# A change to a kernel

A Trainium2 kernel in raw Bass. Each change is traced through the code before it is run; then its result is given, and at the end why.

## The inputs

From the reference program:

~~~python
D_MODEL = 1024
BATCH = 1
SEQ = 1024
DEPTH = 1
DEC_BATCH = 8
DEC_SEQ = 1
PAST_LEN = 8192
PAGE_SIZE = 128
D_MIX = D_MODEL
C_A = D_MIX // 2
C_B = D_MIX - C_A
HEAD_A = 64
H_A = C_A // HEAD_A
LORA_DECAY = 32
LORA_AAA = 32
LORA_GATE = 96
N_SHIFT = 3 * C_A + LORA_DECAY + LORA_AAA + LORA_GATE
N_IN = N_SHIFT + 2 * C_B
SPLIT_A = (C_A, 2 * C_A, 3 * C_A, 3 * C_A + LORA_DECAY, 3 * C_A + LORA_DECAY + LORA_AAA)
CONV_W = 4
LRU_BLOCKS = 8
LRU_BW = C_B // LRU_BLOCKS
LRU_C = 8.0
N_GROUPS = 4
EXP_PER_GROUP = 4
N_EXPERTS = N_GROUPS * EXP_PER_GROUP
TOP_K = 2
D_EXPERT = 256
ALPHA = (2 * DEPTH) ** 0.25
BETA = (8 * DEPTH) ** -0.25
LN_EPS = 1e-5
GN_EPS = 64e-5
kernel_name = "hymba_rwkv7_rglru_hmoe_deepnorm_step"
~~~

The reference program's inputs, by name, type and shape:

~~~text
x_prompt: float32 [1, 1024, 1024]
x_sample: float32 [8, 1, 1024]
c_prompt: float32 [1, 1024]
c_sample: float32 [8, 1024]
state_wkv: float32 [1, 8, 8, 64, 64]
state_shift: float32 [1, 8, 1024]
state_conv: float32 [1, 8, 3, 512]
state_lru: float32 [1, 8, 512]
w_ada: float32 [1, 1024, 6144]
b_ada: float32 [1, 6144]
w_in: float32 [1, 1024, 2720]
mu_shift: float32 [1, 1696]
w0: float32 [1, 512]
w_decay_up: float32 [1, 32, 512]
a0: float32 [1, 512]
w_a_up: float32 [1, 32, 512]
w_g_up: float32 [1, 96, 512]
k_k: float32 [1, 512]
k_a: float32 [1, 512]
r_k: float32 [1, 8, 64]
lnx_gain: float32 [1, 512]
lnx_bias: float32 [1, 512]
conv_w: float32 [1, 4, 512]
conv_b: float32 [1, 512]
w_rgate: float32 [1, 8, 64, 64]
b_rgate: float32 [1, 512]
w_igate: float32 [1, 8, 64, 64]
b_igate: float32 [1, 512]
lru_lambda: float32 [1, 512]
w_out: float32 [1, 1024, 1024]
ln1_gain: float32 [1, 1024]
ln1_bias: float32 [1, 1024]
w_router_group: float32 [1, 1024, 4]
b_router_group: float32 [1, 4]
w_router_expert: float32 [1, 1024, 16]
b_router_expert: float32 [1, 16]
w_exp_gate: float32 [1, 16, 1024, 256]
w_exp_up: float32 [1, 16, 1024, 256]
w_exp_down: float32 [1, 16, 256, 1024]
ln2_gain: float32 [1, 1024]
ln2_bias: float32 [1, 1024]
~~~

## The kernel

This version passes the check below. Parts that the changes do not touch are left out, as marked.

~~~python
from contextlib import ExitStack
import numpy as np
import concourse.bass as bass
from concourse import mybir
ALU = mybir.AluOpType
ACT = mybir.ActivationFunctionType
F32 = mybir.dt.float32
I32 = mybir.dt.int32
U32 = mybir.dt.uint32
AX_X = mybir.AxisListType.X
P = 128
D_MODEL = 1024
KC = D_MODEL // P
SEQ = 1024
DEC = 8
NTOK = SEQ + DEC
NCOL = NTOK + DEC
NJ = 4
HEAD = 64
CHUNK = 64
HALF = 512
GRP = 256
PAD = 3
NEXP = 16
DEXP = 256
ALPHA = 2 ** 0.25
DECAY = float(np.exp(-0.5))
# ... lines 28 to 31 left out
STEPS = 32
# ... lines 33 to 36 left out
ARENA = 53000
class Signal:
    def __init__(self, ctx, nc, name):
        self.sem = ctx.enter_context(nc.semaphore(name))
        self.n = 0
    def on(self, ins, k=1):
        ins.then_inc(self.sem, k)
        self.n += k
def build(nc, x_all, c_t, shift_t, wkv0, conv0, lru0, state_conv, w_ada, b_ada, w_in, w_lo, prm, mu_lo,
# ... lines 46 to 51 left out
    slot_scr = nc.dram_tensor("slot_scr", (STEPS * P, D_MODEL), F32, kind="Internal").ap()
    with ExitStack() as ctx:
        def sb(name, shape, stack=ctx):
            return stack.enter_context(nc.sbuf_tensor(name, shape, F32))
        def sem(name):
            return ctx.enter_context(nc.semaphore(name))
        ps = ctx.enter_context(nc.psum_tensor("ps", [P, 8, 512], F32))
        arena = ctx.enter_context(nc.sbuf_tensor("arena", [P, ARENA], F32))
        at = [0]
        def take(n):
            at[0] += n
            assert at[0] <= ARENA
            return arena[:, at[0] - n:at[0]]
        def v3(ap, a):
            return ap.rearrange("p (a b) -> p a b", a=a)
        hT = v3(take(KC * NCOL), KC)
        yT_at = at[0]
        yT = v3(take(KC * NTOK), KC)
        modT = v3(take(48 * 9), 48)
        ident = take(P)
        blk_ones = take(P)
        blk_mean = take(P)
        ones = take(P)
        mask_dt = v3(take(2 * P), 2)
        mask_ak = v3(take(2 * P), 2)
        mask_d = take(P)
        mask_e = take(P)
        before = take(P)
# ... lines 80 to 85 stand in the diff
        der = v3(take(12 * NJ), 12)
        mu_wa = take(1)[0:64]
# ... lines 88 to 90 left out
        S = v3(take(2 * P), 2)
        sfin = v3(take(NJ * P), NJ)
        lru_last = v3(take(NJ * 9), NJ)
# ... lines 94 to 97 left out
        psm = take(3 * NJ * DEC).rearrange("p (q j b) -> p q j b", q=3, j=NJ)
        pgs = v3(take(NJ * DEC), NJ)
        pxs = v3(take(NJ * DEC), NJ)
        base = at[0]
# ... lines 102 to 122 left out
        win_out = sem("win_out")
# ... lines 124 to 139 left out
        state_out = sem("state_out")
# ... lines 141 to 158 left out
        h2_ready = sem("h2_ready")
        h2_stored = [sem(f"h2_stored{i}") for i in range(2)]
# ... lines 161 to 168 left out
        rank_mm = sem("rank_mm")
        hot_ready = sem("hot_ready")
        hot_used = sem("hot_used")
# ... lines 172 to 174 left out
        ld_xg = [sem(f"ld_xg{i}") for i in range(2)]
# ... lines 176 to 185 left out
        ld_yg = [sem(f"ld_yg{i}") for i in range(2)]
        yg_used = sem("yg_used")
        y_ready = sem("y_ready")
        y_first = sem("y_first")
# ... lines 190 to 192 left out
        chain_v = Signal(ctx, nc, "chain_v")
        chain_a = Signal(ctx, nc, "chain_a")
        chain_p = Signal(ctx, nc, "chain_p")
        pk, pr, pv, prec = (take(PAD + NCOL) for _ in range(4))
# ... lines 197 to 203 left out
        reset = take(HALF)
        work = take(18 * HALF)
        tmp, Y = work[:, 0:HALF], work[:, HALF:2 * HALF]
        kept, ARs = [], []
# ... lines 208 to 214 left out
        lru_bufs = [gbuf[5 * n:5 * n + 5] for n in range(2)]
        prep_bufs = [gbuf[10 + 6 * n:16 + 6 * n] for n in range(2)]
# ... lines 217 to 222 left out
                def take(n):
                    nonlocal o
                    o += n
                    return grpb[:, o - n:o]
# ... lines 227 to 246 left out
            def bank(self, i):
                return ps[:, self.b + i, :]
        grp = [Grp(0), Grp(1)]
# ... lines 250 to 257 left out
        lgt = v3(take(9 * 20), 9)
        rt_a = [v3(take(9 * 4), 9) for _ in range(8)]
        rt_s = [take(9) for _ in range(8)]
        pos1, pos2, pp1, pp2, psn = (take(9) for _ in range(5))
        posu = v3(take(18).bitcast(U32), 2)
        e1 = v3(take(9 * NEXP), 9)
        e2 = v3(take(9 * NEXP), 9)
        asg = v3(take(9 * NEXP), 9)
        rank = v3(take(9 * NEXP), 9)
        carry = v3(take(10 * NEXP), 10)
# ... lines 268 to 284 left out
        SN = NJ * DEC
# ... lines 286 to 294 left out
        s_lru0 = take(SN).rearrange("p (j b) -> p j b", j=NJ)
        mod_rows_sb = take(4 * P)[0:9 * KC]
# ... lines 297 to 303 stand in the diff
        exdn = [v3(arena[:, 2048 * b:2048 * (b + 1)], 2) for b in range(2)]
        xg = v3(take(2 * D_MODEL), 2)
        xgt = [v3(take(D_MODEL), KC) for _ in range(2)]
        sil = take(DEXP)
# ... lines 308 to 319 stand in the diff
        D_W0, D_A0, D_OKA, D_RG, D_IG, D_ML, D_NML, D_TMP = range(8)
        def dcol(q, j):
            return der[:, q, j:j + 1]
        @block.sync
        def _(sp):
            sp.dma_start(cs, c_t).then_inc(ld_cs, 16)
            for dst, src in ((par, prm), (mu_wa, mu_lo[0:64]), (mu_gd, mu_lo[64:160]), (bada, b_ada),
                             (wa_up, w_wa_up), (g_up, w_g_up)):
                sp.dma_start(dst, src).then_inc(ld_const, 16)
# ... lines 329 to 385 left out
            def load_expert(s, b, gu_used=None, dn_used=None):
# ... lines 387 to 393 left out
                sp.dma_start(exdn[b].rearrange("p c d -> p (c d)"),
                             w_dn[bass.ds(ex, 1)].rearrange("a p n -> (a p) n")).then_inc(ld_dn[b], 16)
            sp.wait_ge(hot_ready, 1)
# ... lines 397 to 401 left out
            for i, (r0, rt) in enumerate(TILES):
                sp.wait_ge(y_ready, i + 1)
                sp.dma_start(y_all[r0:r0 + rt, :], fz[i][0:rt]).then_inc(y_stored, 16)
            sp.wait_ge(y_stored, 16 * 9)
        @block.gpsimd
        def _(pool):
            def link(ins):
                chain_p.on(ins)
                pool.wait_ge(chain_p.sem, chain_p.n)
# ... lines 411 to 422 left out
            for n in range(2):
                for dst, src in ((rg, w_rg), (ig, w_ig)):
                    r0 = slice(64 * n, 64 * n + 64)
                    pool.dma_start(dst[r0, :, r0], src[:, r0, :].rearrange("j c d -> c j d")).then_inc(ld_samp, 16)
            link(G.memset(ones, 1.0))
            link(G.memset(eps[:, 1:2], GN_EPS))
            G.memset(eps[:, 0:1], LN_EPS).then_inc(consts_ready, 1)
# ... lines 430 to 448 left out
            select(before, [[1, P]], ALU.is_gt, 0, -1)
            link(G.iota(iota_p, [[1, P]], base=0, channel_multiplier=0, allow_small_or_imprecise_dtypes=True))
# ... lines 451 to 456 stand in the diff
            pool.wait_ge(ht_dve, 9)
            pool.wait_ge(ht_act, 8)
            pool.dma_start(shift_o, hT[:, :, SEQ - 1:NTOK]).then_inc(outs, 16)
            pool.dma_start(convs_o, state_conv[:, 1:3, :]).then_inc(outs, 16)
            for j in range(NJ):
                pool.wait_ge(win_out, 6 + 15 * j + 9)
                pool.dma_start(conv_o[j], prec[:, PAD + SEQ - 3:PAD + NTOK]).then_inc(outs, 16)
# ... lines 464 to 468 left out
            pool.dma_start(wkvp_o.rearrange("j p v -> p j v"), sfin).then_inc(outs, 16)
# ... lines 470 to 473 left out
            for n, q in enumerate((0, 1, 2, 4, 5)):
                src = flat[q].rearrange("(r k) -> r k", k=HEAD).unsqueeze(1).to_broadcast([64, 2, HEAD])
                pool.dma_start(s_row[:, n, :], src).then_inc(HV["s_rows"], 16)
            pool.dma_start(s_vr, flat[3].rearrange("(r k) -> r k", k=32)).then_inc(HV["s_rows"], 16)
            def modulate(i):
                rt = TILES[i][1]
                src = rowb if i < 8 else rows_s
# ... lines 481 to 486 left out
                G.tensor_tensor(n2[0:rt, i % 2, :], n2[0:rt, i % 2, :], src[0:rt, 2, :], ALU.add).then_inc(h2_ready, 1)
# ... lines 488 to 499 left out
            pool.dma_start(lru_o, lru_last).then_inc(outs, 16)
            modulate(8)
            for b in range(2):
                pool.wait_ge(h2_stored[b], 16 * (5 - b))
            pool.wait_ge(route_ready, 1)
            def gather(s, b):
                pool.indirect_dma_start(xg[:, b, :], None, h2_scr,
                                        bass.IndirectOffsetOnAxis(perm[:, s:s + 1], 0)).then_inc(ld_xg[b], 16)
# ... lines 508 to 511 left out
            for b in range(2):
                pool.wait_ge(slot_stored[b], 16 * (STEPS // 2))
            def finish(i):
                rt = TILES[i][1]
                pool.wait_ge(y_normed, i + 1)
# ... lines 517 to 530 stand in the diff
        def _(pe):
            bank = [ps[:, i, :] for i in range(8)]
            pe.wait_ge(silu_ready, 1)
            def mod_mms(n, bank_):
                pe.wait_ge(ld_ada[n % 2], 16 * (n // 2 + 1))
                for m in range(2):
                    for k in range(KC):
                        mm = T.matmul(ps[:, bank_, 16 * m:16 * m + 9], ada[n % 2][:, k, P * m:P * m + P],
                                      csg[:, k, :], start=(k == 0), stop=(k == KC - 1))
                mm.then_inc(mod_mm, 1)
# ... lines 541 to 556 left out
            def project(n, lhs, rows, beside=None):
                for c, (c0, w) in enumerate(COLS):
                    if n:
                        pe.wait_ge(win_out, 3 * (n - 1) + c + 1)
# ... lines 561 to 563 left out
                    mm.then_inc(win_mm, 1)
# ... lines 565 to 761 left out
            def out_half(i, n):
# ... lines 763 to 768 left out
                mm.then_inc(wo_mm, 1)
            def turn_h2(i):
# ... lines 771 to 780 left out
                mm.then_inc(h2_turned, 1)
                pe.wait_ge(h2t_out, i + 1)
                for k in range(KC):
                    mm = T.matmul(ps[0:rt, 6, 20 * i:20 * i + 20], h2t[:, k, 0:rt], wrt[:, k, :],
                                  start=(k == 0), stop=(k == KC - 1))
                mm.then_inc(router_mm, 1)
# ... lines 787 to 794 left out
            for q in range(6):
                mm = T.transpose(bank[6 + q // 4][0:SN, P * (q % 4):P * (q % 4) + P], s_vflat[:, SN * q:SN * q + SN], ident)
            mm.then_inc(SAMP["s_turn"][0], 1)
            out_half(0, 1)
            for i in range(1, 9):
                if i == 4:
                    pe.wait_ge(HV["s_yrow"], 16)
                    T.transpose(bank[7][:, 0:SN], s_yrow, ident[0:SN, 0:SN]).then_inc(SAMP["s_yturn"][0], 1)
# ... lines 803 to 813 left out
                out_half(i, 1)
# ... lines 815 to 825 stand in the diff
                    mm = T.transpose(ps[:, k // 4, P * (k % 4):P * (k % 4) + P], xg[:, b, P * k:P * k + P], ident)
                mm.then_inc(xg_turned, 1)
            def gate_up(s, b):
                for k in range(KC):
                    mm = T.matmul(ps[:, 2 + b, :], xgt[b][:, k, :], exgu[b][:, k, :], start=(k == 0), stop=(k == KC - 1))
                mm.then_inc(gu_mm, 1)
            def turn_hidden(s, b):
                for c in range(2):
                    mm = T.transpose(ps[:, 4 + b, P * c:P * c + P], hid[:, b, P * c:P * c + P], ident)
                mm.then_inc(hid_turned, 1)
            def down(s, b):
                for n in range(2):
                    for c in range(2):
                        mm = T.matmul(ps[:, 6 + n, :], hidt[b][:, c, :], exdn[b][:, c, 512 * n:512 * n + 512],
                                      start=(c == 0), stop=(c == 1))
                mm.then_inc(dn_mm, 1)
            pe.wait_ge(route_ready, 1)
            pe.wait_ge(ld_xg[0], 16)
# ... lines 844 to 847 left out
            pe.wait_ge(ld_xg[1], 16)
# ... lines 849 to 851 left out
            def step(s, i, b, more):
# ... lines 853 to 860 left out
                if more:
                    pe.wait_ge(ld_xg[1 - b], 16 * i + 16 * (1 + b))
# ... lines 863 to 871 left out
            pe.wait_ge(hidt_out, STEPS)
            pe.wait_ge(ys_out, STEPS - 1)
            pe.wait_ge(ld_dn[1], 16 * (STEPS // 2))
            down(STEPS, 1)
        @block.scalar
        def _(act):
            def link(ins):
                chain_a.on(ins)
                act.wait_ge(chain_a.sem, chain_a.n)
# ... lines 881 to 1025 left out
            def h2t_copy(i):
# ... lines 1027 to 1033 left out
                last.then_inc(h2t_out, 1)
# ... lines 1035 to 1083 left out
            act_step(STEPS - 2, 0, True)
            act_step(STEPS - 1, 1, False)
# ... lines 1086 to 1093 stand in the diff
                A.activation(fz[i][0:rt], fz[i][0:rt], ACT.Identity, scale=y_rs[0:rt, i % 2, 0:1],
                             bias=y_rs[0:rt, i % 2, 1:2]).then_inc(y_normed, 1)
            w1 = rt_s[5]
# ... lines 1097 to 1104 left out
            normalise(8)
        @block.vector
# ... lines 1107 to 1112 stand in the diff
                dve.wait_ge(s_, n)
            TT, TS, STT = V.tensor_tensor, V.tensor_scalar, V.scalar_tensor_tensor
            dve.wait_ge(par_tanh, 1)
            link(STT(out=csg, in0=csg, scalar=1.0, in1=cs, op0=ALU.add, op1=ALU.mult))
# ... lines 1117 to 1133 left out
            def mod_rows(n):
                dve.wait_ge(mod_mm, n + 1)
                src = ps[:, n, 0:32].rearrange("p (m b) -> p m b", m=2)[:, :, 0:9]
                TT(modT[:, 2 * n:2 * n + 2, :], src, bada[:, 2 * n:2 * n + 2].unsqueeze(2).to_broadcast([P, 2, 9]),
                   ALU.add).then_inc(mod_out, 1)
            def ht_tile(i):
# ... lines 1140 to 1145 left out
                else:
                    for b_ in range(2):
                        src = ps[:, 2 * (i % 4) + b_, :].rearrange("p (k t) -> p k t", k=4)[:, :, 0:DEC]
                        dst = hT[:, 4 * b_:4 * b_ + 4, SEQ:NTOK]
                        link(TT(dst, src, modT[:, 8 + 4 * b_:12 + 4 * b_, 1:9], ALU.mult))
                        last = TT(dst, dst, modT[:, 4 * b_:4 * b_ + 4, 1:9], ALU.add)
                last.then_inc(ht_dve, 1)
            for i, (r0, rt) in enumerate(TILES):
                dve.wait_ge(ld_x[i // 3], 16 * 3)
                x_ = xn[i][0:rt]
# ... lines 1156 to 1164 left out
            def shift(b_, o, n, mu, rows=P):
                link(TT(tmp[0:rows, 0:n], b_[:, o - 1:o - 1 + n], b_[:, o:o + n], ALU.subtract))
                return STT(out=b_[:, o:o + n], in0=tmp[0:rows, 0:n], scalar=mu, in1=b_[:, o:o + n],
                           op0=ALU.mult, op1=ALU.add)
            S0, S1 = PAD + SEQ, PAD + NTOK
            dve.wait_ge(win_out, 6)
            for b_, mu, rows in ((pwa, mu_wa, 64), (pgd, mu_gd, 96)):
# ... lines 1172 to 1174 left out
                link(STT(out=b_[:, S0:S1], in0=tmp[0:rows, 0:DEC], scalar=mu, in1=b_[:, S0:S1], op0=ALU.mult,
                         op1=ALU.add))
            V.memset(rs, 0.0).then_inc(lora_shifted, 1)
            dve.wait_ge(lora_tanh, 2)
# ... lines 1179 to 1189 stand in the diff
                    return chunks(eP)[:, :, CHUNK - 1:CHUNK].to_broadcast([P, HALF // CHUNK, CHUNK])
# ... lines 1191 to 1274 stand in the diff
                    n1 = it + 1
                    AR0, AR1, bb, k2, Bh, Kh, eP, rkp = kept[hf]
                    def banks2(g, b_, w):
                        return ps[:, 4 * g + b_:4 * g + b_ + 2, 0:w]
                    def four(m):
                        return m.unsqueeze(1).to_broadcast([P, 4, P])
                    def v4(ap):
                        return ap.rearrange("p h a t -> p (h a) t")
                    for g in range(2):
# ... lines 1284 to 1353 stand in the diff
            dve.wait_ge(row_mm, 1)
            V.tensor_copy(mod_rows_sb, ps[0:9 * KC, 0, :]).then_inc(row_out, 1)
# ... lines 1356 to 1433 left out
            for i, (r0, rt) in enumerate(TILES):
# ... lines 1435 to 1441 left out
                z_ = x_ = x1[0:rt, i, :]
# ... lines 1443 to 1451 left out
                if i >= 2:
                    dve.wait_ge(h2_turned, i - 1)
                    dve.wait_ge(h2_stored[i % 2], 16 * (i // 2))
# ... lines 1455 to 1458 left out
            link(TT(lgt[:, 0:8, :], lg_ps[:, 0:8, :], brt.unsqueeze(1).to_broadcast([P, 8, 20]), ALU.add))
            link(TT(lgt[0:DEC, 8, :], lg_ps[0:DEC, 8, :], brt[0:DEC], ALU.add))
# ... lines 1461 to 1470 stand in the diff
            link(V.tensor_reduce(gmax, gl, AX_X, ALU.max))
            done(TT(e_, gl, b4(gmax), ALU.subtract), lg_ready, 1)
            link(TT(eq, gl, b4(gmax), ALU.is_equal))
            first_of_max(oh, eq, left)
# ... lines 1475 to 1488 stand in the diff
            link(TS(t4, f1, -1e30, None, ALU.mult))
            link(TT(el, el, t4, ALU.add))
            link(V.tensor_reduce(w1, el, AX_X, ALU.max))
# ... lines 1492 to 1495 left out
            link(TS(w1, ee, 1.0, None, ALU.add))
            link(V.reciprocal(w1, w1))
            link(TT(w1, w1, pg, ALU.mult))
# ... lines 1499 to 1513 stand in the diff
                    iota_t[:, 0:9].unsqueeze(1).to_broadcast([P, NEXP, 9]), ALU.is_gt))
            link(V.tensor_reduce(ntile, full, AX_X, ALU.add))
            link(V.tensor_tensor_scan(tend, ones[:, 0:NEXP], ntile, 0.0, ALU.mult, ALU.add))
# ... lines 1517 to 1543 stand in the diff
                dve.wait_ge(silu_out, s + 1)
# ... lines 1545 to 1564 left out
            def scales(i):
# ... lines 1566 to 1569 left out
                y_ = y_rs[0:rt, i % 2]
                link(V.reciprocal(y_[:, 0:1], sd[0:rt]))
                done(TS(y_[:, 1:2], mv[0:rt, 0:1], y_[:, 0:1], -1.0, ALU.mult, ALU.mult), y_scale, i + 1)
            for i, (r0, rt) in enumerate(TILES):
# ... lines 1574 to 1580 stand in the diff
                if i:
                    scales(i - 1)
                moments(z_, rt, var_ready, 27 + i + 1)
            scales(8)
def kernel(x_prompt, x_sample, c_prompt, c_sample, state_wkv, state_shift, state_conv, state_lru,
# ... lines 1586 to 1602 left out
    mu = np.asarray(mu_shift)[0]
# ... lines 1604 to 1658 left out
~~~

## The check

Each version is built for the chip and then run in the instruction-level simulator with its race detector on. The run must end, and the outputs must be finite and agree with the reference within bounds. A version can fail by a data race, a semaphore race, a deadlock, NaN or inf, wrong values, a read of memory that it has not written, or a refusal by the build. The simulator fills memory that was never written with NaN and refuses most reads of bytes that still belong to an earlier tile.

## Change 1, to the kernel above

~~~diff
--- before.py
+++ after.py
@@ -80,6 +80,8 @@
         iota_p = take(P)
         iota_s = take(STEPS)
         iota_t = take(STEPS + 1)
+        falling = take(4)
+        diff_s = take(DEC)
         tok_id = take(9)
         valid = take(9)
         par = v3(take(NPRM * NJ), NPRM)
@@ -297,7 +299,10 @@
         at[0] = late
         ge = take(9 * (STEPS + 1)).rearrange("p (i s) -> p i s", i=9)
         wt = take(2 * 9 * STEPS).rearrange("p (a i s) -> p a i s", a=2, i=9)
-        uu = v3(take(4 * P), 4)
+        ge2 = take(9 * (STEPS + 1)).rearrange("p (i s) -> p i s", i=9)
+        psn2 = take(9)
+        pick = take(9 * NEXP)
+        uu = v3(take(9 * P), 9)
         tcmp = v3(take(STEPS * NEXP), STEPS)
         at[0] = late
         exgu = [v3(arena[:, yT_at + 4096 * b:yT_at + 4096 * (b + 1)], KC) for b in range(2)]
@@ -308,12 +313,13 @@
         hid = v3(take(2 * DEXP), 2)
         hidt = [v3(take(DEXP), 2) for _ in range(2)]
         ys = v3(take(2 * D_MODEL), 2)
-        yg = [v3(arena[:, 4096 + 2048 * b:4096 + 2048 * (b + 1)], 2) for b in range(2)]
+        yg = [v3(arena[:, 2048 * b:2048 * (b + 1)], 2) for b in range(4)]
         fz = [arena[:, yT_at + D_MODEL * i:yT_at + D_MODEL * (i + 1)] for i in range(8)] + [xg[:, 0, :]]
         y_rs = take(4).rearrange("p (b x) -> p b x", b=2)
         block = ctx.enter_context(nc.Block())
         V, A, T, G = nc.vector, nc.scalar, nc.tensor, nc.gpsimd
         HV = {**h, **g_, **samp}
+        YG = [(ld_yg[0], 0), (ld_yg[1], 0), (ld_xg[0], 16 * STEPS // 2), (ld_xg[1], 16 * STEPS // 2)]
         ROWS2 = (16, 32, 24, 40)
         def pcol(q, j):
             return par[:, q, j:j + 1]
@@ -451,6 +457,7 @@
             link(G.iota(iota_s, [[1, STEPS]], base=0, channel_multiplier=0, allow_small_or_imprecise_dtypes=True))
             link(G.iota(iota_t, [[P, STEPS + 1]], base=0, channel_multiplier=0, allow_small_or_imprecise_dtypes=True))
             link(G.iota(tok_id, [[P, 9]], base=0, channel_multiplier=1, allow_small_or_imprecise_dtypes=True))
+            link(G.iota(falling, [[-1, 4]], base=4, channel_multiplier=0, allow_small_or_imprecise_dtypes=True))
             select(valid[:, 8:9], [[1, 1]], ALU.is_ge, DEC - 1, -1)
             select(tok_id[:, 8:9], [[1, 1]], ALU.is_ge, DEC - 1, -1)
             G.tensor_scalar(blk_mean, blk_ones, 1.0 / HEAD, None, ALU.mult).then_inc(consts_ready, 1)
@@ -517,14 +524,14 @@
                 link(G.tensor_tensor(fz[i][0:rt], fz[i][0:rt], lnr[0:rt, 2, :], ALU.mult))
                 G.tensor_tensor(fz[i][0:rt], fz[i][0:rt], lnr[0:rt, 3, :], ALU.add).then_inc(y_ready, 1)
             for i, (r0, rt) in enumerate(TILES):
-                if i >= 2:
-                    pool.wait_ge(yg_used, i - 1)
+                if i >= 4:
+                    pool.wait_ge(yg_used, i - 3)
                 for a in range(2):
-                    pool.indirect_dma_start(yg[i % 2][0:rt, a, :], None, slot_scr,
-                                            bass.IndirectOffsetOnAxis(posu[0:rt, a, i:i + 1], 0)).then_inc(ld_yg[i % 2], 16)
-                if i >= 3:
-                    finish(i - 3)
-            for i in range(6, 9):
+                    pool.indirect_dma_start(yg[i % 4][0:rt, a, :], None, slot_scr,
+                                            bass.IndirectOffsetOnAxis(posu[0:rt, a, i:i + 1], 0)).then_inc(YG[i % 4][0], 16)
+                if i >= 4:
+                    finish(i - 4)
+            for i in range(5, 9):
                 finish(i)
             pool.wait_ge(outs, 16 * 9)
         @block.tensor
@@ -815,11 +822,14 @@
                 turn_h2(i if i == 8 else i - 1)
             pe.wait_ge(assigned, 1)
             T.matmul(bank[0][:, 0:9 * NEXP], before, asg.rearrange("p i e -> p (i e)"), start=True, stop=True)
-            T.matmul(bank[1][:, 0:9 * NEXP], ones, asg.rearrange("p i e -> p (i e)"), start=True,
-                     stop=True).then_inc(rank_mm, 1)
+            for i in range(9):
+                mm = T.matmul(bank[1][:, NEXP * (i + 1):NEXP * 10].rearrange("p (i e) -> p i e", e=NEXP), ones,
+                              asg[:, i:i + 1, :].to_broadcast([P, 9 - i, NEXP]), start=(i == 0), stop=(i == 8),
+                              skip_group_check=True)
+            mm.then_inc(rank_mm, 1)
             for n in range(18):
                 pe.wait_ge(hot_ready, n + 1)
-                T.matmul(bank[2][:, 0:STEPS], uu[:, n % 4, :], wt[:, n // 9, n % 9, :], start=(n == 0),
+                T.matmul(bank[2][:, 0:STEPS], uu[:, n % 9, :], wt[:, n // 9, n % 9, :], start=(n == 0),
                          stop=(n == 17)).then_inc(hot_used, 1)
             def turn_rows(s, b):
                 for k in range(KC):
@@ -1086,8 +1096,8 @@
             store(STEPS - 1, 1)
             def first_expert(i):
                 rt = TILES[i][1]
-                act.wait_ge(ld_yg[i % 2], 32 * (i // 2 + 1))
-                A.activation(fz[i][0:rt], yg[i % 2][0:rt, 0, :], ACT.Identity, scale=w1[0:rt, i:i + 1]).then_inc(y_first, 1)
+                act.wait_ge(YG[i % 4][0], YG[i % 4][1] + 32 * (i // 4 + 1))
+                A.activation(fz[i][0:rt], yg[i % 4][0:rt, 0, :], ACT.Identity, scale=w1[0:rt, i:i + 1]).then_inc(y_first, 1)
             def normalise(i):
                 rt = TILES[i][1]
                 act.wait_ge(y_scale, i + 1)
@@ -1107,6 +1117,11 @@
         def _(dve):
             def link(ins):
                 chain_v.on(ins)
+                dve.wait_ge(chain_v.sem, chain_v.n)
+            def lag(ins):
+                chain_v.on(ins)
+                dve.wait_ge(chain_v.sem, chain_v.n - 1)
+            def last_done():
                 dve.wait_ge(chain_v.sem, chain_v.n)
             def done(ins, s_, n):
                 ins.then_inc(s_, 1)
@@ -1179,11 +1194,16 @@
             done(TS(pgd[:, PAD:S1], pgd[:, PAD:S1], 0.5, 0.5, ALU.mult, ALU.add), lora_ready, 1)
             for j in range(NJ):
                 def shift_tile(q, b_, mu):
-                    link(shift(b_, PAD + HALF, HALF, pcol(mu, j)))
-                    link(shift(b_, PAD, HALF, pcol(mu, j)))
-                    link(TT(tmp[:, 0:DEC], b_[:, S1:S1 + DEC], b_[:, S0:S1], ALU.subtract))
-                    return STT(out=psm[:, q, j, :], in0=tmp[:, 0:DEC], scalar=pcol(mu, j), in1=b_[:, S0:S1],
-                               op0=ALU.mult, op1=ALU.add)
+                    parts = ((PAD, HALF, PAD - 1, tmp), (PAD + HALF, HALF, PAD + HALF - 1, Y), (S0, DEC, S1, diff_s))
+                    for o, n, before_, d_ in parts:
+                        lag(TT(d_, b_[:, before_:before_ + n], b_[:, o:o + n], ALU.subtract))
+                    last_done()
+                    for o, n, before_, d_ in parts:
+                        dst = psm[:, q, j, :] if n == DEC else b_[:, o:o + n]
+                        last = STT(out=dst, in0=d_, scalar=pcol(mu, j), in1=b_[:, o:o + n], op0=ALU.mult, op1=ALU.add)
+                        if n == DEC:
+                            return last
+                        lag(last)
                 def chunks(ap):
                     return ap.rearrange("p (c t) -> p c t", t=CHUNK)
                 def ends(eP):
@@ -1191,84 +1211,95 @@
                 dve.wait_ge(win_out, 6 + 15 * j + 3)
                 done(shift_tile(0, pk, MU_K), HV["shifted"], j + 1)
                 V.memset(S[:, 0, :], 0.0).then_inc(s_zero, 1)
-                for hf in range(2):
-                    n1 = 2 * j + hf + 1
-                    sq, lam, cum, eN, aa, kk = prep_bufs[hf]
+                halves = [(2 * j + n + 1, slice(PAD + n * HALF, PAD + (n + 1) * HALF), *prep_bufs[n], *kept[n])
+                          for n in range(2)]
+                for n1, cols, sq, lam, cum, eN, aa, kk, AR0, AR1, bb, k2, Bh, Kh, eP, rkp in halves:
                     dve.wait_ge(HV["ta_ready"], n1)
-                    link(TS(lam, lam, -0.5 * DECAY, -0.5 * DECAY, ALU.mult, ALU.add))
-                    link(TS(aa, aa, 0.5, 0.5, ALU.mult, ALU.add))
-                    link(V.tensor_tensor_scan(cum, reset, lam, 0.0, ALU.mult, ALU.add))
-                    done(TT(lam, cum, lam, ALU.subtract), HV["cum_ready"], n1)
-                for hf in range(2):
-                    n1 = 2 * j + hf + 1
-                    o = PAD + hf * HALF
-                    cols = slice(o, o + HALF)
-                    sq, lam, cum, eN, aa, kk = prep_bufs[hf]
-                    AR0, AR1, bb, k2, Bh, Kh, eP, rkp = kept[hf]
+                    lag(TS(lam, lam, -0.5 * DECAY, -0.5 * DECAY, ALU.mult, ALU.add))
+                for n1, cols, sq, lam, cum, eN, aa, kk, AR0, AR1, bb, k2, Bh, Kh, eP, rkp in halves:
+                    lag(V.tensor_tensor_scan(cum, reset, lam, 0.0, ALU.mult, ALU.add))
+                for n1, cols, sq, lam, cum, eN, aa, kk, AR0, AR1, bb, k2, Bh, Kh, eP, rkp in halves:
+                    lag(TS(aa, aa, 0.5, 0.5, ALU.mult, ALU.add))
+                for n1, cols, sq, lam, cum, eN, aa, kk, AR0, AR1, bb, k2, Bh, Kh, eP, rkp in halves:
+                    TT(lam, cum, lam, ALU.subtract).then_inc(HV["cum_ready"], 1)
+                for n1, cols, sq, lam, cum, eN, aa, kk, AR0, AR1, bb, k2, Bh, Kh, eP, rkp in halves:
                     dve.wait_ge(HV["nrm_ready"], n1)
-                    link(TS(kk, kk, 1e-12, None, ALU.max))
-                    link(V.reciprocal(kk, kk))
-                    link(STT(out=kk, in0=pk[:, cols], scalar=pcol(K_K, j), in1=kk, op0=ALU.mult, op1=ALU.mult))
-                    link(TS(sq, aa, pcol(K_A, j), dcol(D_OKA, j), ALU.mult, ALU.add))
-                    link(TT(k2, pk[:, cols], sq, ALU.mult))
-                    link(TT(bb, kk, aa, ALU.mult))
+                    lag(TS(kk, kk, 1e-12, None, ALU.max))
+                for n1, cols, sq, lam, cum, eN, aa, kk, AR0, AR1, bb, k2, Bh, Kh, eP, rkp in halves:
+                    lag(V.reciprocal(kk, kk))
+                for n1, cols, sq, lam, cum, eN, aa, kk, AR0, AR1, bb, k2, Bh, Kh, eP, rkp in halves:
+                    lag(TS(sq, aa, pcol(K_A, j), dcol(D_OKA, j), ALU.mult, ALU.add))
+                for n1, cols, sq, lam, cum, eN, aa, kk, AR0, AR1, bb, k2, Bh, Kh, eP, rkp in halves:
+                    lag(STT(out=kk, in0=pk[:, cols], scalar=pcol(K_K, j), in1=kk, op0=ALU.mult, op1=ALU.mult))
+                for n1, cols, sq, lam, cum, eN, aa, kk, AR0, AR1, bb, k2, Bh, Kh, eP, rkp in halves:
+                    lag(TT(k2, pk[:, cols], sq, ALU.mult))
+                for n1, cols, sq, lam, cum, eN, aa, kk, AR0, AR1, bb, k2, Bh, Kh, eP, rkp in halves:
+                    lag(TT(bb, kk, aa, ALU.mult))
+                for n1, cols, sq, lam, cum, eN, aa, kk, AR0, AR1, bb, k2, Bh, Kh, eP, rkp in halves:
                     dve.wait_ge(HV["exp_ready"], n1)
-                    link(STT(out=AR0, in0=kk, scalar=-1.0, in1=lam, op0=ALU.mult, op1=ALU.mult))
-                    link(TT(bb, bb, eN, ALU.mult))
-                    link(TT(chunks(Bh), chunks(bb), ends(eP), ALU.mult))
+                    lag(STT(out=AR0, in0=kk, scalar=-1.0, in1=lam, op0=ALU.mult, op1=ALU.mult))
+                for n1, cols, sq, lam, cum, eN, aa, kk, AR0, AR1, bb, k2, Bh, Kh, eP, rkp in halves:
+                    lag(TT(bb, bb, eN, ALU.mult))
+                for n1, cols, sq, lam, cum, eN, aa, kk, AR0, AR1, bb, k2, Bh, Kh, eP, rkp in halves:
+                    lag(TT(chunks(Bh), chunks(bb), ends(eP), ALU.mult))
                 dve.wait_ge(win_out, 6 + 15 * j + 6)
                 link(shift_tile(1, pr, MU_R))
-                for hf in range(2):
-                    n1 = 2 * j + hf + 1
-                    o = PAD + hf * HALF
-                    cols = slice(o, o + HALF)
-                    AR0, AR1, bb, k2, Bh, Kh, eP, rkp = kept[hf]
-                    done(STT(out=rkp, in0=pr[:, cols], scalar=pcol(R_K, j), in1=k2, op0=ALU.mult, op1=ALU.mult),
-                         HV["rkp_ready"], n1)
-                    link(TT(AR1, pr[:, cols], eP, ALU.mult))
-                    link(TT(k2, k2, prep_bufs[hf][3], ALU.mult))
-                    link(TT(chunks(Kh), chunks(k2), ends(eP), ALU.mult))
+                for n1, cols, sq, lam, cum, eN, aa, kk, AR0, AR1, bb, k2, Bh, Kh, eP, rkp in halves:
+                    STT(out=rkp, in0=pr[:, cols], scalar=pcol(R_K, j), in1=k2, op0=ALU.mult,
+                        op1=ALU.mult).then_inc(HV["rkp_ready"], 1)
+                for n1, cols, sq, lam, cum, eN, aa, kk, AR0, AR1, bb, k2, Bh, Kh, eP, rkp in halves:
+                    lag(TT(AR1, pr[:, cols], eP, ALU.mult))
+                for n1, cols, sq, lam, cum, eN, aa, kk, AR0, AR1, bb, k2, Bh, Kh, eP, rkp in halves:
+                    lag(TT(k2, k2, eN, ALU.mult))
+                for n1, cols, sq, lam, cum, eN, aa, kk, AR0, AR1, bb, k2, Bh, Kh, eP, rkp in halves:
+                    lag(TT(chunks(Kh), chunks(k2), ends(eP), ALU.mult))
                 dve.wait_ge(win_out, 6 + 15 * j + 9)
                 if j == 0:
                     dve.wait_ge(mod_mm, 24)
-                for hf in range(2):
-                    o = PAD + hf * HALF
-                    xc = lru_bufs[hf][0]
-                    link(TS(xc, prec[:, o - 3:o - 3 + HALF], pcol(CW0, j), pcol(C_BIAS, j), ALU.mult, ALU.add))
-                    for m in (1, 2):
-                        link(STT(out=xc, in0=prec[:, o - 3 + m:o - 3 + m + HALF], scalar=pcol(CW0 + m, j), in1=xc,
-                                 op0=ALU.mult, op1=ALU.add))
-                    done(STT(out=xc, in0=prec[:, o:o + HALF], scalar=pcol(CW3, j), in1=xc, op0=ALU.mult, op1=ALU.add),
-                         HV["conv_ready"], 2 * j + hf + 1)
-                link(V.tensor_copy(pxs[:, j, :], prec[:, S0:S1]))
+                for n in range(2):
+                    o = PAD + n * HALF
+                    lag(TS(lru_bufs[n][0], prec[:, o - 3:o - 3 + HALF], pcol(CW0, j), pcol(C_BIAS, j), ALU.mult, ALU.add))
+                for m in (1, 2):
+                    for n in range(2):
+                        o = PAD + n * HALF
+                        xc = lru_bufs[n][0]
+                        lag(STT(out=xc, in0=prec[:, o - 3 + m:o - 3 + m + HALF], scalar=pcol(CW0 + m, j), in1=xc,
+                                op0=ALU.mult, op1=ALU.add))
+                lag(V.tensor_copy(pxs[:, j, :], prec[:, S0:S1]))
+                for n in range(2):
+                    o = PAD + n * HALF
+                    xc = lru_bufs[n][0]
+                    STT(out=xc, in0=prec[:, o:o + HALF], scalar=pcol(CW3, j), in1=xc, op0=ALU.mult,
+                        op1=ALU.add).then_inc(HV["conv_ready"], 1)
                 dve.wait_ge(win_out, 6 + 15 * j + 12)
                 link(shift_tile(2, pv, MU_V))
-                for hf in range(2):
-                    n1 = 2 * j + hf + 1
-                    xc, tr, ti, t2, hs = lru_bufs[hf]
-                    dve.wait_ge(HV["lru_exp"], n1)
-                    link(TS(ti, ti, 0.5, 0.5, ALU.mult, ALU.add))
-                    link(TT(ti, ti, xc, ALU.mult))
-                    link(TS(hs, t2, 1.0, None, ALU.add))
-                    link(V.reciprocal(hs, hs))
-                    done(STT(out=t2, in0=t2, scalar=2.0, in1=hs, op0=ALU.mult, op1=ALU.mult), HV["q_ready"], n1)
-                for hf in range(2):
-                    n1 = 2 * j + hf + 1
-                    o = PAD + hf * HALF
-                    dve.wait_ge(HV["bonus_mm"], n1)
-                    done(TT(kept[hf][7], ps[:, 3 + 2 * hf, :], pv[:, o:o + HALF], ALU.mult), HV["bonus_out"], n1)
-                for hf in range(2):
-                    n1 = 2 * j + hf + 1
-                    xc, tr, ti, t2, hs = lru_bufs[hf]
-                    dve.wait_ge(HV["lru_mult"], n1)
-                    link(TT(ti, ti, t2, ALU.mult))
-                    link(V.tensor_tensor_scan(hs, tr, ti, lru_last[:, j, 0:1] if hf else 0.0, ALU.mult, ALU.add))
-                    link(V.tensor_copy(lru_last[:, j, 0:1], hs[:, HALF - 1:HALF]))
-                    dve.wait_ge(win_out, 6 + 15 * j + 15)
-                    y_ = yT[:, NJ + j, HALF * hf:HALF * hf + HALF]
+                for n, (xc, tr, ti, t2, hs) in enumerate(lru_bufs):
+                    dve.wait_ge(HV["lru_exp"], 2 * j + n + 1)
+                    lag(TS(hs, t2, 1.0, None, ALU.add))
+                for xc, tr, ti, t2, hs in lru_bufs:
+                    lag(TS(ti, ti, 0.5, 0.5, ALU.mult, ALU.add))
+                for xc, tr, ti, t2, hs in lru_bufs:
+                    lag(V.reciprocal(hs, hs))
+                for xc, tr, ti, t2, hs in lru_bufs:
+                    lag(TT(ti, ti, xc, ALU.mult))
+                for xc, tr, ti, t2, hs in lru_bufs:
+                    STT(out=t2, in0=t2, scalar=2.0, in1=hs, op0=ALU.mult, op1=ALU.mult).then_inc(HV["q_ready"], 1)
+                for n in range(2):
+                    o = PAD + n * HALF
+                    dve.wait_ge(HV["bonus_mm"], 2 * j + n + 1)
+                    TT(kept[n][7], ps[:, 3 + 2 * n, :], pv[:, o:o + HALF], ALU.mult).then_inc(HV["bonus_out"], 1)
+                for n, (xc, tr, ti, t2, hs) in enumerate(lru_bufs):
+                    dve.wait_ge(HV["lru_mult"], 2 * j + n + 1)
+                    lag(TT(ti, ti, t2, ALU.mult))
+                last_done()
+                for n, (xc, tr, ti, t2, hs) in enumerate(lru_bufs):
+                    start = lru_bufs[0][4][:, HALF - 1:HALF] if n else 0.0
+                    link(V.tensor_tensor_scan(hs, tr, ti, start, ALU.mult, ALU.add))
+                V.tensor_copy(lru_last[:, j, 0:1], lru_bufs[1][4][:, HALF - 1:HALF])
+                dve.wait_ge(win_out, 6 + 15 * j + 15)
+                for n, (xc, tr, ti, t2, hs) in enumerate(lru_bufs):
+                    y_ = yT[:, NJ + j, HALF * n:HALF * n + HALF]
                     last = TT(y_, hs, y_, ALU.mult)
-                    if hf == 0:
-                        link(last)
                 done(last, HV["prep_done"], j + 1)
                 for hf in range(2):
                     it = 2 * j + hf
@@ -1284,70 +1315,74 @@
                         q = grp[g]
                         gi = 2 * it + g + 1
                         dve.wait_ge(HV["gram_b"], gi)
-                        done(TT(q.dtg.rearrange("p h a w t -> p (h a) (w t)"),
+                        TT(q.dtg.rearrange("p h a w t -> p (h a) (w t)"),
                                 banks2(g, 0, 512).rearrange("p b (a x) -> p (b a) x", a=2),
-                                mask_dt.rearrange("p w t -> p (w t)").unsqueeze(1).to_broadcast([P, 4, 256]), ALU.mult),
-                             HV["dt_out"], gi)
+                                mask_dt.rearrange("p w t -> p (w t)").unsqueeze(1).to_broadcast([P, 4, 256]), ALU.mult).then_inc(HV["dt_out"], 1)
                     for g in range(2):
                         q = grp[g]
                         gi = 2 * it + g + 1
                         dve.wait_ge(HV["gram_k"], gi)
-                        done(TT(q.ak.rearrange("p h a w t -> p (h a) (w t)"),
+                        TT(q.ak.rearrange("p h a w t -> p (h a) (w t)"),
                                 banks2(g, 2, 512).rearrange("p b (a x) -> p (b a) x", a=2),
-                                mask_ak.rearrange("p w t -> p (w t)").unsqueeze(1).to_broadcast([P, 4, 256]), ALU.mult),
-                             HV["ak_out"], gi)
-                        done(TT(v4(q.p), q.dtg[:, :, :, 0, :].rearrange("p h a t -> p (h a) t"), four(ident), ALU.add),
-                             HV["p1_out"], gi)
+                                mask_ak.rearrange("p w t -> p (w t)").unsqueeze(1).to_broadcast([P, 4, 256]), ALU.mult).then_inc(HV["ak_out"], 1)
+                        dve.wait_ge(HV["dt_out"], gi)
+                        TT(v4(q.p), q.dtg[:, :, :, 0, :].rearrange("p h a t -> p (h a) t"), four(ident), ALU.add).then_inc(HV["p1_out"], 1)
                     for g in range(2):
                         q = grp[g]
                         gi = 2 * it + g + 1
                         dve.wait_ge(HV["gram_l"], gi)
                         src = banks2(g, 0, 256).rearrange("p b (a t) -> p b a t", a=2)
                         m4 = [m.unsqueeze(1).unsqueeze(1).to_broadcast([P, 2, 2, P]) for m in (mask_d, mask_e)]
-                        link(TT(q.d, src, m4[0], ALU.mult))
-                        done(TT(q.e, src, m4[1], ALU.mult), HV["de_out"], gi)
+                        TT(q.d, src, m4[0], ALU.mult)
+                        TT(q.e, src, m4[1], ALU.mult).then_inc(HV["de_out"], 1)
                     for mm_, out_, b_ in (("p2_mm", "p2_out", 2), ("p3_mm", "p3_out", 2), ("p4_mm", "nt_out", 2)):
                         for g in range(2):
                             gi = 2 * it + g + 1
                             dve.wait_ge(HV[mm_], gi)
-                            done(TT(grp[g].p_flat, grp[g].p_flat, grp[g].bank(b_), ALU.add), HV[out_], gi)
+                            TT(grp[g].p_flat, grp[g].p_flat, grp[g].bank(b_), ALU.add).then_inc(HV[out_], 1)
                     for g in range(2):
                         gi = 2 * it + g + 1
                         dve.wait_ge(HV["f_mm"], gi)
-                        done(V.tensor_copy(grp[g].z_flat, grp[g].bank(2)), HV["z0_out"], gi)
+                        V.tensor_copy(grp[g].z_flat, grp[g].bank(2)).then_inc(HV["z0_out"], 1)
                     for mm_, out_, b_ in (("z1_mm", "z1_out", 2), ("z2_mm", "z2_out", 1)):
                         for g in range(2):
                             gi = 2 * it + g + 1
                             dve.wait_ge(HV[mm_], gi)
-                            done(TT(grp[g].z_flat, grp[g].z_flat, grp[g].bank(b_), ALU.add), HV[out_], gi)
+                            TT(grp[g].z_flat, grp[g].z_flat, grp[g].bank(b_), ALU.add).then_inc(HV[out_], 1)
                     for g in range(2):
                         q = grp[g]
                         gi = 2 * it + g + 1
                         dve.wait_ge(HV["rt_mm"], gi)
-                        done(TT(q.rh, AR1[:, q.c0:q.c0 + GRP], q.bank(0)[:, 0:GRP], ALU.add), HV["rh_out"], gi)
+                        TT(q.rh, AR1[:, q.c0:q.c0 + GRP], q.bank(0)[:, 0:GRP], ALU.add).then_inc(HV["rh_out"], 1)
                         link(TT(q.tt, banks2(g, 2, 256).rearrange("p c (a t) -> p c a t", a=2),
                                 blk_ones.unsqueeze(1).unsqueeze(1).to_broadcast([P, 2, 2, P]), ALU.mult))
                         for n in range(4):
                             t_ = q.tt[:, n % 2, n // 2, :]
                             end = q.c0 + CHUNK * n + CHUNK - 1
                             last = STT(out=t_, in0=ident, scalar=eP[:, end:end + 1], in1=t_, op0=ALU.mult, op1=ALU.add)
-                        done(last, HV["tt_out"], gi)
+                        last.then_inc(HV["tt_out"], 1)
                     for g in range(2):
                         q = grp[g]
                         for n in range(4):
                             cur = 4 * (2 * it + g) + n + 1
                             dve.wait_ge(state_mm, cur)
-                            done(TT(S[:, (n + 1) % 2, :], q.bank(2 + n % 2)[:, 256:384], blk_ones, ALU.mult),
-                                 state_out, cur)
+                            TT(S[:, (n + 1) % 2, :], q.bank(2 + n % 2)[:, 256:384], blk_ones, ALU.mult).then_inc(state_out, 1)
                     dve.wait_ge(HV["mean_mm"], n1)
-                    done(TT(Y, Y, ps[:, 0, :], ALU.subtract), HV["centred"], n1)
+                    TT(Y, Y, ps[:, 0, :], ALU.subtract).then_inc(HV["centred"], 1)
+                    if hf:
+                        dve.wait_ge(state_out, 8 * (it + 1))
+                        lag(V.tensor_copy(sfin[:, j, :], S[:, 0, :]))
                     dve.wait_ge(HV["gsd_ready"], n1)
-                    link(V.reciprocal(eP, eP))
-                    link(TT(Y, Y, eP, ALU.mult))
-                    link(TS(Y, Y, pcol(LNX_G, j), pcol(LNX_B, j), ALU.mult, ALU.add))
-                    link(TT(Y, Y, rkp, ALU.add))
-                    if hf:
-                        link(V.tensor_copy(sfin[:, j, :], S[:, 0, :]))
+                    parts = [slice(GRP * g, GRP * g + GRP) for g in range(2)]
+                    for c_ in parts:
+                        lag(V.reciprocal(eP[:, c_], eP[:, c_]))
+                    for c_ in parts:
+                        lag(TT(Y[:, c_], Y[:, c_], eP[:, c_], ALU.mult))
+                    for c_ in parts:
+                        lag(TS(Y[:, c_], Y[:, c_], pcol(LNX_G, j), pcol(LNX_B, j), ALU.mult, ALU.add))
+                    for c_ in parts:
+                        lag(TT(Y[:, c_], Y[:, c_], rkp[:, c_], ALU.add))
+                    last_done()
                     done(TT(yT[:, j, HALF * hf:HALF * hf + HALF], Y, ps[:, 2, :], ALU.mult), HV["half_done"], n1)
             def pb(q):
                 return par[:, q, :].unsqueeze(2).to_broadcast([P, NJ, DEC])
@@ -1461,10 +1496,11 @@
             def b4(x_):
                 return x_.unsqueeze(2).to_broadcast([P, 9, 4])
             def first_of_max(o_, eq, left):
-                link(V.memset(left, 1.0))
-                for m in range(4):
-                    link(TT(o_[:, :, m], eq[:, :, m], left, ALU.mult))
-                    link(TT(left, left, o_[:, :, m], ALU.subtract))
+                link(TT(eq, eq, falling.unsqueeze(1).to_broadcast([P, 9, 4]), ALU.mult))
+                link(V.tensor_reduce(left, eq, AX_X, ALU.max))
+                link(TT(o_, eq, b4(left), ALU.is_equal))
+            def by_group(x_):
+                return x_.rearrange("p i (m e) -> p i m e", m=4)
             gl = lgt[:, :, 0:4]
             e_, oh, el, f1, f2, t4, c4, eq = rt_a
             gmax, gsum, em, ee, left, w1, w2, pg = rt_s
@@ -1475,14 +1511,9 @@
             dve.wait_ge(ex_ready, 1)
             link(V.tensor_reduce(gsum, e_, AX_X, ALU.add))
             link(V.reciprocal(pg, gsum))
-            for m in range(4):
-                src = lgt[:, :, 4 + 4 * m:8 + 4 * m]
-                om = b4(oh[:, :, m])
-                if m == 0:
-                    link(TT(el, src, om, ALU.mult))
-                else:
-                    link(TT(t4, src, om, ALU.mult))
-                    link(TT(el, el, t4, ALU.add))
+            picked = pick.rearrange("p (i m e) -> p i m e", i=9, m=4)
+            link(TT(picked, by_group(lgt[:, :, 4:20]), oh.unsqueeze(3).to_broadcast([P, 9, 4, 4]), ALU.mult))
+            link(V.tensor_reduce(el, picked.rearrange("p i m e -> p i e m"), AX_X, ALU.add))
             link(V.tensor_reduce(em, el, AX_X, ALU.max))
             link(TT(eq, el, b4(em), ALU.is_equal))
             first_of_max(f1, eq, left)
@@ -1499,15 +1530,13 @@
             link(TT(w2, w1, ee, ALU.mult))
             link(TT(f1, f1, b4(valid), ALU.mult))
             link(TT(f2, f2, b4(valid), ALU.mult))
-            for m in range(4):
-                link(TT(e1[:, :, 4 * m:4 * m + 4], f1, b4(oh[:, :, m]), ALU.mult))
-                link(TT(e2[:, :, 4 * m:4 * m + 4], f2, b4(oh[:, :, m]), ALU.mult))
+            for e_a, f_a in ((e1, f1), (e2, f2)):
+                link(TT(by_group(e_a), f_a.unsqueeze(2).to_broadcast([P, 9, 4, 4]),
+                        oh.unsqueeze(3).to_broadcast([P, 9, 4, 4]), ALU.mult))
             done(TT(asg, e1, e2, ALU.add), assigned, 1)
             dve.wait_ge(rank_mm, 1)
-            tot = ps[:, 1, 0:9 * NEXP].rearrange("p (i e) -> p i e", i=9)
-            link(V.memset(carry[:, 0, :], 0.0))
-            for i in range(9):
-                link(TT(carry[:, i + 1, :], carry[:, i, :], tot[:, i, :], ALU.add))
+            V.memset(carry[:, 0, :], 0.0)
+            link(V.tensor_copy(carry[:, 1:10, :], ps[:, 1, NEXP:10 * NEXP].rearrange("p (i e) -> p i e", e=NEXP)))
             link(TT(rank, carry[:, 0:9, :], ps[:, 0, 0:9 * NEXP].rearrange("p (i e) -> p i e", i=9), ALU.add))
             full = asg.rearrange("p i e -> p (i e)").rearrange("p (e m) -> p e m", e=NEXP)
             link(TT(full, carry[:, 9, :].unsqueeze(2).to_broadcast([P, NEXP, 9]),
@@ -1517,27 +1546,38 @@
             link(TT(tbase, tend, ntile, ALU.subtract))
             link(TS(tbase, tbase, float(P), None, ALU.mult))
             link(TT(rank, rank, tbase.unsqueeze(1).to_broadcast([P, 9, NEXP]), ALU.add))
-            for a, (e_a, pos, pp) in enumerate(((e1, pos1, pp1), (e2, pos2, pp2))):
-                link(TT(e_a, e_a, rank, ALU.mult))
-                link(V.tensor_reduce(pos, e_a, AX_X, ALU.add))
-                link(V.tensor_copy(posu[:, a, :], pos))
-                link(TT(ge, pos.unsqueeze(2).to_broadcast([P, 9, STEPS + 1]),
-                        iota_t.unsqueeze(1).to_broadcast([P, 9, STEPS + 1]), ALU.is_ge))
-                link(V.tensor_reduce(psn, ge, AX_X, ALU.add))
-                link(TS(psn, psn, float(-P), float(P), ALU.mult, ALU.add))
-                link(TT(pp, pos, psn, ALU.add))
-                link(TT(wt[:, a], ge[:, :, 0:STEPS], ge[:, :, 1:STEPS + 1], ALU.subtract))
-                link(TT(wt[:, a], wt[:, a], tok_id.unsqueeze(2).to_broadcast([P, 9, STEPS]), ALU.mult))
+            both = ((0, e1, pos1, pp1, ge, psn), (1, e2, pos2, pp2, ge2, psn2))
+            for a, e_a, pos, pp, ge_, n_ in both:
+                lag(TT(e_a, e_a, rank, ALU.mult))
+            for a, e_a, pos, pp, ge_, n_ in both:
+                lag(V.tensor_reduce(pos, e_a, AX_X, ALU.add))
+            for a, e_a, pos, pp, ge_, n_ in both:
+                lag(TT(ge_, pos.unsqueeze(2).to_broadcast([P, 9, STEPS + 1]),
+                       iota_t.unsqueeze(1).to_broadcast([P, 9, STEPS + 1]), ALU.is_ge))
+            for a, e_a, pos, pp, ge_, n_ in both:
+                lag(V.tensor_reduce(n_, ge_, AX_X, ALU.add))
+            for a, e_a, pos, pp, ge_, n_ in both:
+                lag(TT(wt[:, a], ge_[:, :, 0:STEPS], ge_[:, :, 1:STEPS + 1], ALU.subtract))
+            for a, e_a, pos, pp, ge_, n_ in both:
+                lag(TS(n_, n_, float(-P), float(P), ALU.mult, ALU.add))
+            for a, e_a, pos, pp, ge_, n_ in both:
+                lag(TT(wt[:, a], wt[:, a], tok_id.unsqueeze(2).to_broadcast([P, 9, STEPS]), ALU.mult))
+            for a, e_a, pos, pp, ge_, n_ in both:
+                lag(TT(pp, pos, n_, ALU.add))
+            for a, e_a, pos, pp, ge_, n_ in both:
+                lag(V.tensor_copy(posu[:, a, :], pos))
+            for b in range(2):
+                dve.wait_ge(h2_stored[b], 16 * (5 - b))
             link(TT(tcmp, iota_s.unsqueeze(2).to_broadcast([P, STEPS, NEXP]),
                     tend.unsqueeze(1).to_broadcast([P, STEPS, NEXP]), ALU.is_ge))
             link(V.tensor_reduce(texp_f, tcmp, AX_X, ALU.add))
             link(TS(texp_f, texp_f, float(NEXP - 1), None, ALU.min))
             link(V.tensor_copy(texp, texp_f))
             for n in range(18):
-                if n >= 4:
-                    dve.wait_ge(hot_used, n - 3)
+                if n >= 9:
+                    dve.wait_ge(hot_used, n - 8)
                 pp = (pp1, pp2)[n // 9]
-                TS(uu[:, n % 4, :], iota_p, pp[:, n % 9:n % 9 + 1], None, ALU.is_equal).then_inc(hot_ready, 1)
+                TS(uu[:, n % 9, :], iota_p, pp[:, n % 9:n % 9 + 1], None, ALU.is_equal).then_inc(hot_ready, 1)
             dve.wait_ge(hot_used, 18)
             done(V.tensor_copy(perm, ps[:, 2, 0:STEPS]), route_ready, 1)
             def dve_hid(s, b):
@@ -1574,7 +1614,7 @@
                 gb = (rowb if i < 8 else rows_s)[:, 3, :]
                 z_ = fz[i][0:rt]
                 dve.wait_ge(y_first, i + 1)
-                done(STT(out=z_, in0=yg[i % 2][0:rt, 1, :], scalar=w2[0:rt, i:i + 1], in1=z_, op0=ALU.mult, op1=ALU.add),
+                done(STT(out=z_, in0=yg[i % 4][0:rt, 1, :], scalar=w2[0:rt, i:i + 1], in1=z_, op0=ALU.mult, op1=ALU.add),
                      yg_used, i + 1)
                 link(TT(z_, z_, gb[0:rt], ALU.mult))
                 link(STT(out=z_, in0=x1[0:rt, i, :], scalar=ALPHA, in1=z_, op0=ALU.mult, op1=ALU.add))
~~~

### Trace

1. The hunks, in order.
 - `falling` (4 columns) and `diff_s` (8) join the constants.
 - The late area gains `ge2`, `psn2` and `pick`; `uu` grows from 4 to 9 slots.
 - `yg` becomes four buffers at arena 0..8192; `YG` pairs them with `ld_yg` and `ld_xg`.
 - The Pool engine gains an iota, and its gather and `finish` loops run four deep.
 - The rank totals in bank 1 become nine accumulating matmuls.
 - ScalarE's `first_expert` uses the new waits.
 - `lag` and `last_done` appear; `shift_tile`, the decay prep, the conv and the LRU are interleaved over two halves.
 - In the chunk phase `done` becomes a bare `then_inc`; `sfin` moves; the norm splits into 256-column parts.
 - Routing is vectorised, `carry` is copied from PSUM, and two `h2_stored` waits are added.

2. `lag` waits for `chain_v.n - 1`. With pairs A0, A1, B0, B1, the wait after A1 covers A0, so B0 may read A0; the wait after B0 covers A1. VectorE's queue is strict FIFO by the Trainium skill's PSUM page, but its VectorE page warns that same-engine read-after-write still needs a semaphore. Each dependent pair must therefore lie two chained instructions apart or have another wait.

3. `shift_tile`. The differences go to `tmp`, `Y` and `diff_s`, then `last_done()`. All three are taken before any in-place write, so column PAD+HALF-1 is still unshifted when the second half reads it; the old reversed order is not needed. The sample part reads `b_[S1:S1+8]` minus `b_[S0:S1]`, as before. The second STT is chained but only the third is waited through `done` or `link`; FIFO covers it, and `tt_out` likewise signals only the last of four STTs.

4. Is `Y` free as scratch? In the loop its last use for the previous `j` is the `half_done` TT, which `done` waits for, and its PE and ScalarE readers precede `gsd_ready`. At `j` = 0 `Y` lies between `tmp` (already written by the earlier shifts) and the rest of `work`. What else shared those bytes is left out.

5. Prep, by hand.
 - `lam0, lam1, cum0, cum1, aa0, aa1`: cum0 starts after lam0, and `TT(lam, cum, lam)` comes after aa0 is complete, hence after both scans.
 - `kk0, kk1, recip0, recip1, sq0, sq1, STT kk0, STT kk1, k2, bb`: each reader is at least two links behind its writer. aa1 is complete after kk0's lag, before sq1.
 - `AR0` stands between `bb` and `bb*eN`; `Bh0` follows bb0 by two.
 - rkp reads k2 before `k2*eN`, with the two AR1 instructions between.
 - The 16 names match 2+6+8 tuple entries.

6. Does waiting for both halves first make a cycle? Formerly cum_ready 1 was issued before the wait for ta_ready 2; now both `ta_ready` waits come first. Likewise both `lru_exp` waits precede the first `q_ready`. If ScalarE waited for cum_ready 1 before making ta_ready 2, this would hang. ScalarE's lines are left out. The printed lines show no such wait, so this remains an open risk.

7. Conv and LRU. xc0, xc1, m1, m1, m2, m2, then the pxs copy whose lag completes m2 for half 1; the final STTs are safe. In the LRU, hs0, hs1, ti0, ti1, recip0, recip1, tixc0, tixc1, then STT: recip1 is complete. The `ti*t2` for half 1 follows a lag that completes tixc1. The scan for half 1 takes its start from `lru_bufs[0][4]`, behind a `link`. `lru_last` gets half 1's end, the same value as before.

8. Chunk phase. `q.p` reads `dtg` after an explicit `dt_out` wait. `p_flat` and `z_flat` are re-read only after a PE semaphore; the PE lines that tie p2_mm to p1_out are unprinted. `sfin` waits for `state_out` 8*(it+1), which is 4*(2*it+1)+4, the last value; n=3 wrote `S[:, 0]`. Reciprocal, multiply, affine and add alternate 256-column parts, then `last_done()`. These close.

9. Rank totals. At i=0 the output is columns 16..160 with `start`, clearing bank 1's bits and writing blocks 1..9. At i=4 blocks 5..9 accumulate; at i=8 only block 9. Block m holds the sum over i<m, exactly the old `carry[m]`. Shapes are [P, 9-i, 16] on both sides, at most 144 columns, one bank. The copy fills `carry[1:10]`. The unlinked memset of `carry[:, 0]` precedes the linked copy on a FIFO engine.

10. `first_of_max`: eq times 4,3,2,1, maximum, equality gives one unique first hit. `falling` is written on Pool before the `blk_mean` increment of `consts_ready`. `picked` has (i, m, e) with `oh` over m; the reduction over the rearranged m gives `el`. `e1` and `e2` become f over e times oh over m, as before. Three free dimensions, as `m4` already uses.

11. Position loops: each step is two links behind its source, including n0, n1, wt0, wt1, then `TS(n_)`. `uu` has 9 slots: n=9 waits hot_used 1, n=17 waits 9.

12. Late area in columns: formerly ge 297, wt 576, uu 512, tcmp 512, ending at 1897. Now ge2 and pick end at 1323, uu at 2475, tcmp at 2987. The growth past 1897 is written by uu and tcmp, after `dve.wait_ge(h2_stored[b], 16 * (5 - b))` (80 and 64, the full counts for nine tiles). pick is inside the old extent but is written earlier; the earlier occupant is not printed. xg and xgt alias this area, but gathers wait for `route_ready`.

13. `yg`: buffers 0 and 1 cover `exdn`. The gathers follow slot_stored 256 on both parities, so every row store, hence every down matmul, is over. hT spans 8320 columns, so 8192 fits. `ld_xg` ends the experts at 16*16=256; tile 2 waits 288, tile 6 waits 320, and gather 6 waits yg_used 3, after tile 2's reads. Tiles 0, 4, 8 wait 32, 64, 96. Tile 8 may be gathered only after yg_used 5. `finish` runs 0..4 in the loop and 5..8 after it, and the gather needed to normalise tile i-4 is already issued.

14. No printed line yields a fault. The riskiest new access is the gather into `yg[0]` over `exdn[0]`, closed by the `slot_stored` waits. What remains is ScalarE's unprinted order against the paired waits of step 6 (a hang), then aliasing of `Y` and `pick`. The forecast is a pass.

Verdict before the run: it passes the check (chance of passing: 73 in 100).

### Result

The version passed the check.

## Why change 1 passed

A near version failed with a data race:

~~~text
RaceCondition: Single-core race (core 0)
WRITE(arena) without proper synchronization with prior op READ(arena) that updates h2_stored0 to 80, but this WRITE only waited on h2_stored0 >= 64. The prior op is SDMA packets on HWDGE queue of SP (qSPDynamicHW) engines 0,1,2,3,4,5,6,7 (#102 on engine 0).
Prior Instruction I-218 :  SP DMACopy wait:S[h2_ready]>=9 out=[dt.float32@h2_scr_set+1048576:[[1024, 8], [1, 1024]]] in=[dt.float32@arena_set+45006:[[53000, 8], [1, 1024]]] queue=qSPDynamicHW mode=Copy oob_is_err=True cce_op=AluOpType.bypass single_packet=False ant_dge_precooked=True  update:S[h2_stored0]+=16
[cut]
~~~

From that version to this one:

~~~diff
--- before.py
+++ after.py
@@ -1567,4 +1567,6 @@
             for a, e_a, pos, pp, ge_, n_ in both:
                 lag(V.tensor_copy(posu[:, a, :], pos))
+            for b in range(2):
+                dve.wait_ge(h2_stored[b], 16 * (5 - b))
             link(TT(tcmp, iota_s.unsqueeze(2).to_broadcast([P, STEPS, NEXP]),
                     tend.unsqueeze(1).to_broadcast([P, STEPS, NEXP]), ALU.is_ge))
~~~

The place where it could most easily break is the re-used late area. `ge2`, `psn2`, `pick` and a nine-slot `uu` move the end of `tcmp` from 1897 to 2987 columns past `late`, with `tcmp` at 2475..2987. Old readers of those bytes must have finished.

In the near version nothing showed that one of them had. I-218 is SP's store of the last tile: `h2_scr_set+1048576` is row 1024, 8 rows, read from arena column 45006. That store takes `h2_stored0` to 80. The blamed write had waited only for 64, which is VectorE's own `dve.wait_ge(h2_stored[i % 2], 16 * (i // 2))` at i = 8. The message is cut before it names the writer; likely it is the `tcmp` write that follows the two added lines, though `uu` comes later and is also in the grown area.

The added `dve.wait_ge(h2_stored[b], 16 * (5 - b))` waits for 80 and 64: five even and four odd tiles. The rule comes from the message, and the Trainium skill's DMA page agrees: only the full completion count shows that a DMA is done. Pool has the same waits before its gathers, but they do not hold VectorE. The kernel before the change had no such VectorE wait and a shorter area; likely it did not reach column 45006, but the offset of `late` is not printed.

The trace in hindsight. The forecast was right. Step 12 decided it: the new end at 2987 columns and the waits for 80 and 64 recount correctly, and the near version's message names that semaphore and value. Step 14 called the gather into `yg[0]` the riskiest new access, while the near version broke on the write that step 12 guards; the `slot_stored` waits stand unchanged. Steps 4, 6, 8, 10 and 12 leaned on left-out lines: the earlier users of `Y` and `pick`, ScalarE's order against the paired waits, PE's links, and how VectorE comes behind the second `consts_ready` increment. The pass settles the hang of step 6 and those aliasing doubts for the simulator only; on a chip, not run.

To carry over. When a change enlarges buffers in a re-used arena region, check that the engine writing the grown part waits for the final completion count of every DMA that still reads the old occupant, including the last tile's store, either itself or through a later signal of an engine that has waited for it.
